# A change to a kernel

A Trainium2 kernel in Tile. Each change is traced through the code before it is run; then its result is given, and at the end why.

## The inputs

From the reference program:

~~~python
D_MODEL = 1024
BATCH = 1
SEQ = 512
DEPTH = 1
N_META = 16
D_FF = 2816
RET_HEADS = 4
RET_DK = 256
RET_DV = 512
RET_CHUNK = 128
ATT_HEADS = 8
ATT_DH = 128
IDX_HEADS = 8
IDX_DH = 64
TOPK_MAX = 256
DSA_QBLOCK = 32
ROPE_THETA = 10000.0
EPS = 1e-6
RET_QK = RET_HEADS * RET_DK
RET_V = RET_HEADS * RET_DV
ATT_W = ATT_HEADS * ATT_DH
IDX_Q = IDX_HEADS * IDX_DH
IN_SPLITS = (RET_QK, RET_QK, RET_V, RET_V, ATT_W, ATT_W, ATT_W, IDX_Q, IDX_DH, IDX_HEADS, D_MODEL, D_MODEL)
D_IN = sum(IN_SPLITS)
kernel_name = 'hybrid_retention_dsa_macaron'
_drawn_inputs = setup_inputs
def setup_inputs(seed: int = 0) -> dict:
    key = jax.random.key(seed)
    ks = jax.random.split(key, 16)
    f32 = jnp.float32
    def dense(k, fan_in, fan_out):
        return jax.random.normal(k, (DEPTH, fan_in, fan_out), f32) * fan_in ** -0.5
    def gain(k, shape):
        return 1.0 + 0.02 * jax.random.normal(k, shape, f32)
    return {
        'x': jax.random.normal(ks[0], (BATCH, SEQ, D_MODEL), f32),
        'meta_tokens': jax.random.normal(ks[1], (N_META, D_MODEL), f32),
        'ffn1_norm': gain(ks[2], (DEPTH, D_MODEL)),
        'ffn1_w_gate': dense(ks[3], D_MODEL, D_FF),
        'ffn1_w_up': dense(ks[4], D_MODEL, D_FF),
        'ffn1_w_down': dense(ks[5], D_FF, D_MODEL),
        'mix_norm': gain(ks[6], (DEPTH, D_MODEL)),
        'w_in': dense(ks[7], D_MODEL, D_IN),
        'w_ret_out': dense(ks[8], RET_V, D_MODEL),
        'w_att_out': dense(ks[9], ATT_W, D_MODEL),
        'w_mix_out': dense(ks[10], D_MODEL, D_MODEL),
        'ffn2_norm': gain(ks[11], (DEPTH, D_MODEL)),
        'ffn2_w_gate': dense(ks[12], D_MODEL, D_FF),
        'ffn2_w_up': dense(ks[13], D_MODEL, D_FF),
        'ffn2_w_down': dense(ks[14], D_FF, D_MODEL),
        'final_norm': gain(ks[15], (D_MODEL,)),
    }
def setup_inputs(seed=0):
    import zlib
    import numpy as np
    out = dict(_drawn_inputs(seed))
    spreads = {}
    factors = {'ffn1_norm': 5.001, 'mix_norm': 3.563, 'ffn2_norm': 7.467, 'final_norm': 2.86}
    for name, (base, spread) in spreads.items():
        noise = np.random.default_rng([zlib.crc32(name.encode()), seed]).standard_normal(out[name].shape)
        drawn = base * np.exp(spread * noise) if base else spread * noise
        out[name] = __import__('jax').numpy.asarray(drawn.astype(out[name].dtype))
    for name, factor in factors.items():
        out[name] = (out[name] * factor).astype(out[name].dtype)
    return out
~~~

## The kernel

This version passes the check below. Parts that the changes do not touch are left out, as marked.

~~~python
import math
from contextlib import ExitStack
import numpy as np
import concourse.bass as bass
import concourse.tile as tile
from concourse import mybir
from concourse.masks import make_identity
from concourse._compat import with_exitstack
F32 = mybir.dt.float32
F32R = mybir.dt.float32r
AF = mybir.ActivationFunctionType
ALU = mybir.AluOpType
PSUM = bass.MemoryType.PSUM
DRAM = bass.MemoryType.DRAM
P = 128
D = 1024
KD = D // P
S = 512
NM = 16
T = S + NM
TX = 576
WPAD = 64
TH = T // 2
XO = 48
FF = 2816
NF = FF // P
# ... lines 27 to 68 left out
def kernel_body(ctx: ExitStack, tc: tile.TileContext, x, meta, g1, wg1, wu1, wd1, gm,
                      w_in, w_ro, w_ao, w_mo, g2, wg2, wu2, wd2, gf, rope, decay, causal, out):
# ... lines 71 to 73 left out
    wg1, wu1, wd1, w_in = wg1[0], wu1[0], wd1[0], w_in[0]
    w_ro, w_ao, w_mo = w_ro[0], w_ao[0], w_mo[0]
    wg2, wu2, wd2 = wg2[0], wu2[0], wd2[0]
    ctx.enter_context(tc.manual_schedule(engines={mybir.EngineType.PE}))
    def pool(name, bufs=1, space=None, side=None):
        kw = {} if space is None else {"space": space}
        if side is not None:
            kw["side"] = side
        return tc.tile_pool(name=name, bufs=bufs, reuse_waits="tile", **kw)
    cpool = ctx.enter_context(tc.tile_pool(name="cpool", bufs=1))
    xpool = ctx.enter_context(tc.tile_pool(name="xpool", bufs=1))
    wpool = ctx.enter_context(tc.tile_pool(name="wpool", bufs=2))
    dpool = ctx.enter_context(tc.tile_pool(name="dpool", bufs=1, space=DRAM))
# ... lines 87 to 95 left out
    def split(src, hi, lo, eng=nc.vector):
        nc.scalar.activation(hi, src, AF.Copy)
        eng.tensor_tensor(lo, src, hi.bitcast(F32), ALU.subtract)
    def split_gain(src, gain, hi, lo):
        ins = nc.scalar.activation(hi, src, AF.Identity, scale=gain)
        nc.vector.scalar_tensor_tensor(lo, src, gain, hi.bitcast(F32), ALU.mult, ALU.subtract)
        return ins
    w_at = [8]
    def load_w(src, nk, n):
        raw = wpool.tile([P, 2048], F32, tag="raw", name="raw", bufs=2)
        v = raw[:, : nk * n].rearrange("p (k c) -> p k c", k=nk)
        nc.sync.dma_start(v, src.rearrange("(k p) c -> p k c", p=P))
        return v
    def split_w(v, eng=nc.vector):
        nk, n = v.shape[1], v.shape[2]
        hi = wpool.tile([P, 1024 + WPAD], F32R, tag="whi", name="whi", bufs=3)[:, w_at[0] :]
        lo = wpool.tile([P, 1024 + WPAD], F32R, tag="wlo", name="wlo", bufs=3)[:, w_at[0] :]
        hv = hi[:, : nk * n].rearrange("p (k c) -> p k c", k=nk)
        lv = lo[:, : nk * n].rearrange("p (k c) -> p k c", k=nk)
        split(v, hv, lv, eng)
        return hv, lv
    def mm3(outs, w, xs, nk, first=True, last=True, onto=False, between=()):
        wh, wl = w
        for k in range(nk):
# ... lines 120 to 123 left out
            for i, (a, b) in enumerate(((wh, xh), (wh, xl), (wl, xh))):
                for o, sl in outs:
                    nc.tensor.matmul(o, a[:, k, :], b[:, sl], start=first and k == 0 and i == 0,
                                     stop=last and k == nk - 1 and i == 2, skip_group_check=onto)
    class Cols:
        def __init__(self, src, c0, n, nk=KD, step=2):
            self.src, self.c0, self.n, self.nk, self.step = src, c0, n, nk, step
# ... lines 131 to 133 left out
        def next(self):
# ... lines 135 to 137 left out
            if j == 0:
                n = min(self.step, self.n - i) * P
                c = self.c0 + i * P
                self.raw = load_w(self.src[: self.nk * P, c : c + n], self.nk, n)
# ... lines 142 to 168 left out
    def rstd_of(col, n, dim, dst, sp, psum, tail):
# ... lines 170 to 172 left out
        r = sp.tile([P, 5], F32, tag="rcol", name="rcol", bufs=2)
        nc.gpsimd.tensor_tensor(r[:, :nb], ms[:, :nb], mhalf[:, :nb], ALU.pow)
        yield True
        yield True
        diag, hi, lo = (tmp() for _ in range(3))
        hi, lo = hi.bitcast(F32R), lo.bitcast(F32R)
        nc.vector.tensor_tensor(diag[:, :S].rearrange("p (b c) -> p b c", b=4),
                                ident.unsqueeze(1).to_broadcast([P, 4, P]),
                                r[:, :4].unsqueeze(2).to_broadcast([P, 4, P]), ALU.mult)
        if n > S:
            nc.vector.tensor_scalar(diag[:, S:n], ident[:, tail : tail + n - S], r[:, 4:5], None, ALU.mult)
        split(diag[:, :n], hi[:, :n], lo[:, :n])
        ps = psum()
        for c0 in range(0, n, S):
            cs = slice(c0, min(c0 + S, n))
            for i, part in enumerate((hi, lo)):
                nc.tensor.matmul(ps[:, cs], ones_r, part[:, cs], start=i == 0, stop=i == 1)
        nc.scalar.activation(dst, ps[:, :n], AF.Copy)
        yield False
    def wide(n):
        return -(-n // 64) * 64
    def add_square(h, ssum, first, tpool, n=T, bufs=2, eng=nc.gpsimd):
        if first:
            nc.scalar.activation(ssum[:, :n], h, AF.Square)
        else:
            sq = tpool.tile([P, wide(n)], F32, tag="sq", name="sq", bufs=bufs)
            nc.scalar.activation(sq[:, :n], h, AF.Square)
            eng.tensor_tensor(ssum[:, :n], ssum[:, :n], sq[:, :n], ALU.add)
    R = cpool.tile([P, T], F32, name="R", tag="R", bufs=2)
    late = {}
    ssum2 = cpool.tile([P, T], F32, name="ssum2", tag="ssum2")
    hd = dpool.tile([KD, P, S], F32, name="hd")
    vst = dpool.tile([6, P, 4, 4, P], F32, name="vst")
    vd = dpool.tile([6, 2, P, P], F32, name="vd")
    fq = dpool.tile([P, 4, S], F32, name="fq")
# ... lines 208 to 220 stand in the diff
        nc.gpsimd.memset(p.tile([P, n], F32, tag=f"gap{n}", name="gap"), 0.0)
    gap(cpool, 8)
    xlast = cpool.tile([P, KD, 32], F32, name="xlast")
    nc.gpsimd.memset(xlast, 0.0)
    def in_two(src, hi, lo):
        nc.scalar.activation(hi, src, AF.Copy)
        return lambda: nc.vector.tensor_tensor(lo, src, hi.bitcast(F32), ALU.subtract)
    def in_two_by_dma(src, hi, lo):
        nc.scalar.activation(hi, src, AF.Copy)
        nc.scalar.activation(lo, src, AF.Copy, scale=-1.0)
        return lambda: nc.gpsimd.dma_start(lo, src, accum_op=ALU.add)
    BUSY = {mybir.EngineType.PE, mybir.EngineType.Activation, mybir.EngineType.DVE}
    def steps_through(steps, ahead=None):
        ws = {}
        def pre(i):
            if i < len(steps):
                steps[i][0]()
        def upper(i):
            if i < len(steps):
                v = steps[i][1]()
                if isinstance(v, tuple):
                    ws[i] = v
                    return
                n, c = v.shape[1:]
                at = (*steps[i], w_at[0])[3]
                hi, lo = (wpool.tile([P, 1024 + WPAD], F32R, tag=t, name=t, bufs=3)[:, at : at + n * c]
                          .rearrange("p (k c) -> p k c", k=n) for t in ("whi", "wlo"))
                ws[i] = (hi, lo, (in_two, in_two_by_dma)[len(steps[i]) > 4](v, hi, lo))
        def lower(i):
            if i < len(steps):
                ws[i][2]()
        for i in range(4):
            pre(i)
        for i in range(2):
# ... lines 255 to 259 left out
        while i < len(steps):
            while begun <= i + (ahead or [4])[0]:
# ... lines 262 to 264 left out
            steps[i][2](ws.pop(i)[:2], lambda: lower(i + 2))
            yield
            i += 1
    class Sevens:
        def __init__(self, n, width, wg, wu):
            self.n, self.th, self.width, self.wg, self.wu = n, n // 2, width, wg, wu
            self.one, self.two = slice(0, n // 2), slice(n // 2, n)
# ... lines 272 to 281 left out
        spill = {}
# ... lines 283 to 287 left out
        def hidden(self, f, src, which=(0, 1)):
            hid = self.hid
            if f not in hid:
                h, l = (self.hidp.tile([P, 2, self.width], F32R, tag=f"h{c}{f // 2 % 3}", name=f"h{c}")[:, :, : self.n]
# ... lines 292 to 295 left out
            return in_two(src, *(hid[f, 2] if len(which) == 2 else hid[f + which[0]]))
        def spare(self, c, name):
            return self.hidp.tile([P, 2, self.width], F32, tag=f"h{c}2", name=name)[:, :, : self.n]
# ... lines 299 to 303 left out
        def quarter(self, r, c):
            return self.xn[r - 1][:, :, (self.one, self.two)[c - 1]]
# ... lines 306 to 320 left out
        def split_x(self, ks, sl):
            for k in ks:
                split(self.xn[k // 4][:, k % 4, sl], *(t[:, sl] for t in xs(k)))
        def moving(self, name):
# ... lines 325 to 327 left out
            k0, sl = {"B11": (0, self.one), "B21": (4, self.one), "B22": (4, self.two)}[name]
# ... lines 329 to 388 left out
        def pair_steps(self, f, soon):
            d, th = {}, self.th
            def take_gate(i, ps, other):
# ... lines 392 to 394 left out
                if other is not None:
# ... lines 396 to 398 left out
                elif i == 2:
                    self.behind.append(lambda: nc.scalar.activation(st[:, 2], ps[:, :th], AF.Silu))
                elif i == 3:
                    nc.scalar.activation(st[:, 3], g[:, 3], AF.Silu)
            def take_up(i, ps, other):
# ... lines 404 to 407 left out
                if other is not None:
# ... lines 409 to 414 left out
                elif soon:
                    nc.vector.tensor_tensor(u[:, 2], ps[:, :th], st[:, 2], ALU.mult)
                    self.hidden(f, tiles[:, 1], (1,))()
                else:
                    nc.scalar.activation(u[:, 2], ps[:, :th], AF.Copy)
                    nc.vector.tensor_tensor(u, u, st, ALU.mult)
                    if f in self.spill:
                        self.spill[f](u)
# ... lines 423 to 432 left out
    fp = f1s.enter_context(pool("f1"))
    later = ExitStack()
    if True:
# ... lines 436 to 471 left out
        def load_first(raw, i, ks):
            src = wg1[:, i * P : (i + 1) * P].rearrange("(k p) c -> p k c", p=P)
            nc.sync.dma_start(raw[:, ks], src[:, ks])
        first_raw = [wpool.tile([P, 2048], F32, tag="raw", name="raw", bufs=2)[:, : KD * P]
                     .rearrange("p (k c) -> p k c", k=KD) for _ in range(2)]
        lo, hi = slice(0, 4), slice(4, 8)
        for cs, ks in zip(half, (lo, hi)):
            for b in range(2):
                load_x(b, cs)
            load_first(first_raw[0], 0, ks)
# ... lines 482 to 488 left out
        def turned(h, ks):
# ... lines 490 to 492 left out
            for i, k in enumerate(ks):
# ... lines 494 to 496 left out
            return ps, hs, w, ks
        def taken(t, i):
            ps, hs, w, ks = t
            xh, xl = xs(ks[i])
            split_gain(ps[:, i * w : (i + 1) * w], gains[:, 0, ks[i] : ks[i] + 1], xh[:, hs], xl[:, hs])
        def kept(t, on_act):
            ps, hs, w, ks = t
            n = len(ks)
            k = slice(ks[0] % 4, ks[-1] % 4 + 1, 2) if n > 1 else slice(ks[0] % 4, ks[0] % 4 + 1)
            dst = hT4[ks[0] // 4][:, k, hs]
# ... lines 507 to 511 left out
        def new_w():
            return [wpool.tile([P, 1024 + WPAD], F32R, tag=n, name=n, bufs=3)[:, w_at[0] : w_at[0] + 1024]
                    .rearrange("p (k c) -> p k c", k=KD) for n in ("whi", "wlo")]
        def gate_part(i, h, ks, which=(0, 1, 2)):
            o, sl = halves(pss[i], CUT0)[0][h]
            w = first_ws[i]
            for k in ks:
                xh, xl = xs(k)
                for j in which:
# ... lines 521 to 530 left out
        with tc.manual_schedule(engines={mybir.EngineType.PE, mybir.EngineType.Activation, mybir.EngineType.DVE}):
# ... lines 532 to 538 left out
            def weights(i, ks):
                split(first_raw[i][:, ks], first_ws[i][0][:, ks], first_ws[i][1][:, ks])
# ... lines 541 to 543 left out
            weights(0, lo)
# ... lines 545 to 553 left out
            weights(0, hi)
# ... lines 555 to 617 left out
        hidp = hids.enter_context(pool("hid"))
        s1 = Sevens(T, TX, wg1, wu1)
        s1.hidp = hidp
        s1.token_sums(ttp)
        one, two = s1.one, s1.two
# ... lines 623 to 629 left out
        with tc.manual_schedule(engines=BUSY):
# ... lines 631 to 647 left out
            s1.sums = s1.rooms = wss.enter_context(pool("ws", 1, side="right"))
# ... lines 649 to 675 left out
        def down(f0, nf, taken_by, order=range(KD), load=load_w):
            raws = {}
            steps = []
            for c in order:
                def pre(c=c):
                    if c % 2 == 0:
                        raws[c] = load(wd1[f0 * P : (f0 + nf) * P, c * P : (c + 2) * P], nf, 2 * P)
                def src(c=c):
                    return raws[c // 2 * 2][:, :, c % 2 * P : (c % 2 + 1) * P]
                def run(w, lower, c=c):
                    ps = [s1.bank("psd")[:, :TH] for _ in range(2)]
                    mm3([(ps[0], one), (ps[1], two)], w, lambda k: s1.hid[f0 + k], nf)
                    lower()
                    s1.catch_up()
                    for p_, sl in zip(ps, (one, two)):
                        nc.vector.scalar_tensor_tensor(hT[c][:, sl], p_, 0.5, hT[c][:, sl], ALU.mult, ALU.add)
                    taken_by(c)
                    s1.next_sum4()
                steps.append((pre, src, run))
            return steps
# ... lines 696 to 698 left out
        def finish(c, half):
            sl = (one, two)[half]
            h, gain, begins = hT[c][:, sl], gains[:, 1, c : c + 1], c == 4 * half
            d = {}
            def upper():
                if (c < 4) == (half == 0):
                    new_x(c, XO)
                xh, total = xs(c)[0][:, sl], late["s"][:, sl]
# ... lines 707 to 710 left out
            def lower():
                xh, xl = (t[:, sl] for t in xs(c))
                total = late["s"][:, sl]
# ... lines 714 to 719 left out
        def turn(tags):
            tags.append(tags.pop(0))
            return tags[-1]
        room_tags, part_tags, raw_tags = ["hh2", "hl2"], ["hh0", "hl0", "hh2", "hl2"], ["R", "ssum2", "R"]
        def one_row(tag):
            return cpool.tile([P, T], F32, tag=tag, name="hraw", bufs=2 if tag == "R" else 1)
        def spill1(f, u):
            k = (f - F0) // 2
            all4 = hidp.tile([P, 2, TX], F32, tag=turn(room_tags), name="ts")[:, :, :T].rearrange("p a (b t) -> p a b t", b=2)
# ... lines 729 to 735 left out
        blocks = {}
# ... lines 737 to 740 left out
        def bring_two(k):
            total, other = one_row("R")[:, :S], one_row("ssum2")[:, :S]
            for t in (total, other):
                in_order(t, wrows1[0][:, k, C2])
            pool_order(total, wrows1[1][:, k, C2], accum_op=ALU.add)
            return [total, other]
        def bring_first(k):
            t = hidp.tile([P, S], F32, tag="wq", name="wq")
            pool_order(t, wrows1[0][:, k, C1])
            return [t]
        def sums1(k):
            total, other, first = blocks["now"]
# ... lines 753 to 757 left out
        def bring_next(k):
            blocks["now"] = bring_two(k + 1)
            pool_order(wx1[3, :, k + 1, :], wrows1[1][:, k + 1, C1])
        def next_first(k):
            if k:
                blocks["now"] += bring_first(k)
        def nothing(k):
            pass
        s1.spill = {f: (lambda u, f=f: s1.behind.append(lambda: spill1(f, u))) for f in range(F0, F1, 2)}
        s1.extra = [lambda k=k, do=do: do(k) for k in range(8) for do in (next_first, nothing, sums1, bring_next)][:31]
        unit, ahead, streams = {}, [4], {}
        def load_row(src, nk, n):
            v = unit["p"].tile([P, T], F32, tag="xr", name="raw", bufs=6)[:, : nk * n].rearrange("p (k c) -> p k c", k=nk)
# ... lines 771 to 776 left out
        def product1(tag, src, which, pool_of, taken, onto=None):
            steps, ws = [], []
            for j in range(4):
                d = {}
                def pre(j=j, d=d, ws=ws):
                    if j % 2 == 0:
                        t = unit["p"].tile([P, 2048], F32, tag="wr", name="raw", bufs=2) if (tag, j) in SPARE_W else \
                            wpool.tile([P, 2048], F32, tag="raw", name="raw", bufs=2)
                        ws.append(t.rearrange("p (k c) -> p k c", k=4))
                    d["w"] = ws[j // 2][:, j % 2 * 2 : j % 2 * 2 + 2]
                    in_order(d["w"], src[:, 2 * j : 2 * j + 2, :])
                    first = tag == "X" or (tag == "Z" and j < 2)
                    d["x"] = one_row(turn(raw_tags)) if first else unit["p"].tile([P, T], F32, tag="xr", name="raw", bufs=6)
                    in_order(d["x"].rearrange("p (k t) -> p k t", k=2), hx1[which, :, 2 * j : 2 * j + 2, :])
                def upper(d=d):
                    hi, lo = (wpool.tile([P, 1024 + WPAD], F32R, tag=t, name=t, bufs=3)[:, w_at[0] :][:, : 2 * S]
                              .rearrange("p (k c) -> p k c", k=2) for t in ("whi", "wlo"))
                    lower_w = in_two(d["w"], hi, lo)
                    xp = hidp.tile([P, 2, TX], F32R, tag=turn(part_tags), name="xp")[:, :, :T]
                    lower_x = in_two(d["x"], xp[:, 0], xp[:, 1])
                    d["xp"] = xp.rearrange("p a (k t) -> p a k t", k=2)
                    return hi, lo, lambda: (lower_w(), lower_x())
                def run(w, lower, j=j, d=d):
                    if j == 0 and onto is None:
                        streams[tag] = [unit[pool_of].tile([P, S], F32, tag="bank", name=f"ps{tag}")[:, :TH] for _ in range(4)]
                    if (tag, j) == ("Q", 0):
                        ahead[0] = 4
                    pss = streams[onto or tag]
                    h, l = (d["xp"][:, i] for i in range(2))
                    first, last = j == 0 and onto is None, j == 3
                    parts = [finish(*i) for i in FINISHED.get((tag, j), ())]
                    begun = 2 - len(parts)
                    for c in range(4):
                        for k in range(2):
                            for i, (a, m) in enumerate(((w[0], h), (w[0], l), (w[1], h))):
                                nc.tensor.matmul(pss[c], a[:, k, c * P : (c + 1) * P], m[:, k, :],
                                                 start=first and k == 0 and i == 0, stop=last and k == 1 and i == 2,
                                                 skip_group_check=onto is not None)
                        if c == 0:
                            lower()
                        if last:
# ... lines 818 to 826 left out
        def added1(*to):
            def taken(c, ps):
                for half, right in to:
                    h = hT[4 * right + c][:, (one, two)[half]]
                    nc.vector.scalar_tensor_tensor(h, ps, 0.5, h, ALU.mult, ALU.add)
            return taken
        def begin_sums(c):
            if c == 0:
                late["R"] = cpool.tile([P, T], F32, name="R2", tag="R", bufs=2)
                late["s"] = cpool.tile([P, T], F32, name="ssum2", tag="ssum2")
# ... lines 837 to 845 left out
        steps = down(0, 4, keep_sums)
        for f in range(F0, NF, 2):
            steps += s1.pair_steps(f, False)
        n_busy = len(steps)
        steps += product1("X", wrows1[0][:, :, C1], 0, "A", added1((0, 0)))
        steps += product1("Z", wrows1[1][:, :, C1], 2, "B", added1((0, 0)))
        steps += down(F1, 2, begin_sums, load=load_row)
# ... lines 853 to 856 left out
        steps += product1("Q", wrows1[1][:, :, C2], 7, "A", last_taken)
        dv = {}
        first, second = slice(0, 2 * P), slice(2 * P, 4 * P)
        def enter_mixer():
# ... lines 861 to 867 left out
            dv["norm"] = rstd_steps(late["s"], T, D, late["R"], fp, lambda: mm_tile("psn"))
# ... lines 869 to 879 left out
        def normed_out(i):
            ps, r = early_ps[i], late["R"][:, early[i][1]]
# ... lines 882 to 892 left out
        def with_norm(ks):
            for k in ks:
                nc.vector.scalar_tensor_tensor(hT[k], hT[k], gains[:, 1, k : k + 1], late["R"], ALU.mult, ALU.mult)
# ... lines 896 to 905 left out
        def split_xn(ks, sl):
            for k in ks:
                split(hT[k][:, sl], *(t[:, sl] for t in xs(k)))
        def early_step(i):
# ... lines 910 to 914 left out
            def run(w, lower):
# ... lines 916 to 919 left out
                elif i == 4:
# ... lines 921 to 998 left out
        class Values:
# ... lines 1000 to 1009 left out
            def sums(self, n, j):
# ... lines 1011 to 1017 left out
                elif n == 3:
# ... lines 1019 to 1049 left out
            def steps(self, nxt, beside):
# ... lines 1051 to 1053 left out
                def step(i):
                    n, name, bank_ = self.PRODUCTS[i // 2]
                    j, onto = i % 2 * 2, i // 2 in (2, 4, 5, 6)
# ... lines 1057 to 1059 left out
                    def run(w, lower):
# ... lines 1061 to 1066 left out
                        for t in range(2):
                            for k in range(2):
                                xh, xl = self.tokens(name, j + k, t)
                                for m, (a, b) in enumerate(((xh, w[0]), (xl, w[0]), (xh, w[1]))):
                                    nc.tensor.matmul(d[bank_][t], a, b[:, k, :], start=not onto and j + k + m == 0,
                                                     stop=j + k == 3 and m == 2, skip_group_check=onto)
# ... lines 1073 to 1118 left out
        blocks["now"] = bring_two(0) + bring_first(0)
        pool_order(wx1[3, :, 0, :], wrows1[1][:, 0, C1])
        pipe = steps_through(steps, ahead)
        with tc.manual_schedule(engines=BUSY):
# ... lines 1123 to 1151 left out
            s1.split_x(range(4, 8), two)
# ... lines 1153 to 1158 left out
            ahead[0] = 6
            bankst.close()
            for name in "AB":
                unit[name] = bankst.enter_context(pool(f"f1{name}", 4, PSUM))
# ... lines 1163 to 1165 left out
    w_at[0] = 0
# ... lines 1167 to 1172 left out
    def rope_swap(ps, cos, sin, half, n, eng=nc.gpsimd):
        a, b = tmp(), tmp()
        av, bv = a[:, :n], b[:, :n]
        for r in range(0, P, 2 * half):
            lo, hi = slice(r, r + half), slice(r + half, r + 2 * half)
            nc.scalar.activation(bv[hi], ps[lo], AF.Copy)
            nc.scalar.activation(bv[lo], ps[hi], AF.Copy)
# ... lines 1180 to 1183 left out
    def index_steps():
# ... lines 1185 to 1189 left out
        for j in (3, 2, 1):
            n = P * (j + 1)
            for h0 in range(0, IH, 2):
# ... lines 1193 to 1195 left out
                for i, (a, b) in enumerate(((qh, ikh), (qh, ikl), (ql, ikh))):
                    for ps, r in zip(pair, (0, 64)):
                        nc.tensor.matmul(ps[:, :n], a[r : r + 64, qs], b[r : r + 64, :n], start=i == 0, stop=i == 2)
                rels = [tmp() for _ in pair]
                for rel, ps in zip(rels, pair):
# ... lines 1201 to 1225 left out
        src = vst[i].rearrange("p c b d -> p c (b d)")
# ... lines 1227 to 1264 left out
    if True:
# ... lines 1266 to 1295 left out
        def index_keys(i):
# ... lines 1297 to 1300 left out
            elif i == 1:
# ... lines 1302 to 1344 left out
        def decayed(h):
# ... lines 1346 to 1348 left out
            for kb in range(5):
# ... lines 1350 to 1352 left out
                ks = slice(kb * P, kb * P + kn)
                for k in range(2):
                    for i, (a, b) in enumerate(((rk[k][0], rq[k][0]), (rk[k][0], rq[k][1]), (rk[k][1], rq[k][0]))):
                        nc.tensor.matmul(ps[:kn, :n], a[:, ks], b[:, KQ[kb] :],
# ... lines 1357 to 1405 left out
        def norm_diag(h):
            d = heads[h]
            diag = tmp()[:, :S]
            d["diag"] = hi, lo = [tmp()[:, :S].bitcast(F32R) for _ in range(2)]
            TT(diag.rearrange("p (b c) -> p b c", b=4), ident.unsqueeze(1).to_broadcast([P, 4, P]),
               d["rcol"][:, :4].unsqueeze(2).to_broadcast([P, 4, P]), ALU.mult)
            return in_two(diag, hi, lo)
# ... lines 1413 to 1432 left out
        def tiles(key, src, c0, n, nk=KD, width=P):
            def one(i):
                def pre():
                    if i % 2 == 0:
                        m = min(2, n - i) * width
                        raws[key, i] = load_w(src[: nk * P, c0 + i * width : c0 + i * width + m], nk, m)
# ... lines 1439 to 1446 left out
        def proj(name, sl, between, behind):
            def run(w, lower):
                if sl is None:
# ... lines 1450 to 1457 left out
        def steps_of(tiles_, runs, *how):
            return [(*t, r, 0, *how) for t, r in zip(tiles_, runs)]
        THREE = ((2, pair), (4, pair), (7, pair))
        def gates_of(h):
# ... lines 1462 to 1468 left out
            def behind_1(ps):
# ... lines 1470 to 1473 left out
                elif h > 1:
                    two_normed_parts(p, 0)
            def behind_2(ps):
# ... lines 1477 to 1479 left out
                elif h > 1:
                    two_normed_parts(p, 2)
            def behind_3(ps):
# ... lines 1483 to 1487 left out
                    picks["steps"] = select_steps()
                elif h == 1:
# ... lines 1490 to 1501 left out
            elif h:
                some_picks = (3, lambda: pick(1))
                inside = [(sums,), (spread,), (some_picks,), (some_picks,)]
            runs = [proj("psrg", REAL, i, b) for i, b in zip(inside, (behind_0, behind_1, behind_2, behind_3))]
# ... lines 1506 to 1699 left out
    def bring_blocks(k):
        ts = []
        for tag, (half, cs) in zip(("R", "R", "ssum2", "score3"), BLOCKS):
            ts.append(block_room(tag))
            tc.keep_in_program_order(nc.sync.dma_start(ts[-1], wrows[half][:, k, cs]))
        return ts
    def block_sums(k, *ts):
        for i, (to, x, y, op) in enumerate(BLOCK_SUMS):
            tc.keep_in_program_order(nc.vector.tensor_tensor(ts[to], ts[x], ts[y], op))
            nc.sync.dma_start(wx[i, :, k, :], ts[to])
    def out_tile(ps):
        w = ao_cols.next()
        mm3([(ps, slice(0, S))], w, lambda k: ao_parts[k], KD - 1, onto=True)
# ... lines 1713 to 1716 left out
    with pool("ao") as ao:
        vo = [ao.tile([P, AH, S], F32R, tag=f"vo{i}", name="vo") for i in range(2)]
        ao_parts = [(vo[0][:, c, :], vo[1][:, c, :]) for c in range(AH)]
        with pool("at") as at:
# ... lines 1721 to 1811 left out
            for h in range(AH):
                more = h + 1 < AH
                scores(q, k)
                if h > 1:
                    block_sums(h - 2, *blocks)
                    blocks = bring_blocks(h - 1)
# ... lines 1818 to 1834 left out
                if h == 1:
                    blocks = bring_blocks(0)
# ... lines 1837 to 1842 left out
        mgp = mgs.enter_context(pool("mgp", 1, side="right"))
        mg = []
        with pool("ou") as ou:
            tp.update(pool=ou, bufs=3)
            sa = []
            for c in range(2):
                t = ou.tile([P, S], F32, tag="gate", name="gate", bufs=1)
                nc.scalar.dma_start(t, gd[c])
                gate_acc(c, t)
            n_left = ga.at
            while ga.at < ga.n:
                sa.append(gate_a(sm_tile("psga")))
            psats = [out_tile_ends(*a) for a in psats]
            for c in range(KD):
                if c < len(psats):
                    ps = psats[c]
                else:
                    w = ao_cols.next()
                    ps = sm_tile("psat")
                    mm3([(ps, slice(0, S))], w, lambda k: ao_parts[k], KD)
                if c < n_left:
                    t = ou.tile([P, S], F32, tag="sa", name="sa", bufs=3)
                    nc.scalar.dma_start(t, gd[KD + c])
                else:
                    t = sa[c - n_left]
                nc.vector.scalar_tensor_tensor(t, t, 1.0, ps, ALU.add, ALU.mult)
                if c in doubled:
                    nc.vector.tensor_tensor(t, t, acc_r[c], ALU.add)
                else:
                    nc.vector.scalar_tensor_tensor(t, t, 0.5, acc_r[c], ALU.mult, ALU.add)
                mh = mgp.tile([P, S], F32R, tag=f"mh{c}", name="mh")
                ml = mgp.tile([P, S], F32R, tag=f"ml{c}", name="ml")
                if c in doubled:
                    nc.scalar.activation(mh, t, AF.Copy, scale=0.5)
                    nc.vector.scalar_tensor_tensor(ml, t, 0.5, mh.bitcast(F32), ALU.mult, ALU.subtract)
# ... lines 1878 to 1887 stand in the diff
    hTok = [hpool.tile([P, D], F32, tag=f"hTok{b}", name=f"hTok{b}") for b in range(4)]
    ssum3 = hpool.tile([P, S], F32, tag="ssum3", name="ssum3")
    R3 = hpool.tile([P, S], F32, tag="R3", name="R3")
    s2 = Sevens(S, S, wg2, wu2)
    s2.sums = ctx.enter_context(pool("sums2", 1))
    with pool("om") as ou:
        tp.update(pool=ou, bufs=3)
        def to_tokens(c, hc):
            ps = sm_tile("psht")
            for b in range(4):
                nc.tensor.transpose(ps[:, b * P : (b + 1) * P], hc[:, b * P : (b + 1) * P], ident)
            for b in range(4):
                nc.scalar.activation(hTok[b][:, c * P : (c + 1) * P], ps[:, b * P : (b + 1) * P], AF.Copy)
        cols = Cols(w_mo, 0, KD)
        pend = None
        for c in range(KD):
            hc = ou.tile([P, S], F32, tag="hc", name="hc", bufs=4)
            nc.scalar.dma_start(hc, hd[c])
            w = cols.next()
            ps = sm_tile("psmo")
            mm3([(ps, slice(0, S))], w, lambda k: mg[k], KD)
            if pend:
                to_tokens(*pend)
            nc.vector.tensor_tensor(hc, ps, hc, ALU.add)
            h, l = new_x(c)
            if c % 4 == 0:
                s2.new_scaled()
            xc = s2.xn[c // 4][:, c % 4, :]
            nc.scalar.activation(xc, hc, AF.Identity, scale=gains[:, 2, c : c + 1])
            split(xc, h[:, :S], l[:, :S])
            add_square(hc, ssum3, c == 0, ou, S)
            pend = (c, hc)
        last_tokens = lambda a=pend: to_tokens(*a)
        RS = slice(0, S)
        norm = rstd_steps(ssum3, S, D, R3, ou, lambda: sm_tile("psn"))
# ... lines 1923 to 1937 left out
    R = R3
    mixps.close()
    with pool("hid2") as hidp, ExitStack() as later:
        s2.hidp, s2.banks = hidp, later.enter_context(pool("f2ps", 8, PSUM))
        s2.token_sums(later.enter_context(pool("tt2")))
        s2.rooms = later.enter_context(pool("rooms2"))
        one, two = s2.one, s2.two
# ... lines 1945 to 1980 left out
        def products(ps, b, k, w, j, first, last, onto=False):
            h, l = s2.hid[k]
            bs = slice(b * P, (b + 1) * P)
            for i, (a, m) in enumerate(((h, w[0]), (h, w[1]), (l, w[0]))):
                nc.tensor.matmul(ps, a[:, bs], m[:, j, :], start=first and i == 0, stop=last and i == 2,
                                 skip_group_check=onto)
        def down(f0, nf, n, taken_by):
            d = {}
            steps = []
            for at in range(n):
                c, k0 = divmod(at * 2, nf)
                def pre(at=at, c=c, k0=k0):
                    if at % 2 == 0:
                        d["raw"] = wpool.tile([P, 2048], F32, tag="raw", name="raw", bufs=2).rearrange("p (k c) -> p k c", k=4)
                    d[at] = d["raw"][:, at % 2 * 2 : at % 2 * 2 + 2]
                    rows = slice((f0 + k0) * P, (f0 + k0 + 2) * P)
                    nc.sync.dma_start(d[at], wd2[rows, c * S : (c + 1) * S].rearrange("(k p) c -> p k c", p=P))
                def run(w, lower, c=c, k0=k0):
                    if k0 == 0:
                        d["ps"] = [s2.bank("psd") for _ in range(4)]
                    for b in range(4):
                        for k in range(k0, k0 + 2):
                            products(d["ps"][b], b, f0 + k, w, k - k0, k == 0, k == nf - 1)
                        if b == 1:
                            lower()
                            s2.catch_up()
                    if k0 == nf - 2:
                        for b in range(4):
                            add_sums(b, slice(c * S, (c + 1) * S), d["ps"][b])
                            taken_by(b, c)
                    s2.next_sum4()
                steps.append((pre, lambda at=at: d[at], run))
            return steps, d
        def keep(b, c):
            pass
        fin = {}
        def square_sum(b, i, cs):
            junk = fin["p"].tile([P, 512], F32, tag="junk", name="junk", bufs=2)
            nc.scalar.activation(junk[:, : cs.stop - cs.start], hTok[b][:, cs], AF.Square,
                                 accum_out=fin["sums"][:, b, i : i + 1])
        def mean(b, i, last):
            at = fin["sums"][:, b, i : i + 1]
            nc.vector.tensor_scalar(at, at, 1.0 / D, fin["sums"][:, b, i - 1 : i] if i else EPS, ALU.mult, ALU.add)
            if last:
                r = fin["p"].tile([P, 1], F32, tag="fr", name="fr", bufs=4)
                nc.gpsimd.tensor_tensor(r, at, mhalf[:, 0:1], ALU.pow)
                return r
        def gain(b, cs):
            h = hTok[b][:, cs]
            nc.vector.tensor_tensor(h, h, fin["gfb"][:, cs], ALU.mult)
        def finish(b, i, cs, last=False):
            square_sum(b, i, cs)
            gain(b, cs)
            return mean(b, i, last)
        def leave(b, r):
            rows = slice(b * P, (b + 1) * P)
            nc.vector.tensor_scalar(hTok[b][:, :512], hTok[b][:, :512], r, None, ALU.mult)
            nc.sync.dma_start(out[rows, :512], hTok[b][:, :512])
            nc.scalar.activation(hTok[b][:, 512:], hTok[b][:, 512:], AF.Copy, scale=r)
            nc.scalar.dma_start(out[rows, 512:], hTok[b][:, 512:])
        room_tags, part_tags, raw_tags = ["hh2", "hl2"], ["hh0", "hl0", "hh2", "hl2"], [0, 1, 0, 2]
        def turn(tags):
            tags.append(tags.pop(0))
            return tags[-1]
        def spill(f, u):
            k = (f - F0) // 2
            ts = hidp.tile([P, 2, S], F32, tag=turn(room_tags), name="ts").rearrange("p a (b t) -> p (a b) t", b=2)
            for i, (a, b) in enumerate(((u[:, 1], u[:, 0]), (u[:, 3], ts[:, 0]), (u[:, 3], u[:, 1]), (u[:, 2], ts[:, 1]))):
# ... lines 2049 to 2055 stand in the diff
                return cpool.tile([P, T], F32, tag="R", name="hraw", bufs=2)[:, :S]
            if i == 1:
                return cpool.tile([P, T], F32, tag="ssum2", name="hraw")[:, :S]
            return hpool.tile([P, S], F32, tag="ssum3", name="hraw")
# ... lines 2060 to 2106 stand in the diff
                    for b in range(2):
                        add_sums(2 * half + b, cs, pss[b])
            return taken
        def finished(half, i, cs, last=False):
            rs = {}
            for b in (2 * half, 2 * half + 1):
                behind.append(lambda b=b: rs.update({b: finish(b, i, cs, last)}))
            if last:
                for b in (2 * half, 2 * half + 1):
                    behind.append(lambda b=b: leave(b, rs[b]))
        def lower_left_done(pss):
            added((1, C1))(pss)
            finished(1, 0, C1)
        def lower_half_done(pss):
            added((1, C2), (0, C2))(pss)
            finished(1, 1, C2, True)
        def upper_left_done(pss):
            added((0, C1))(pss)
            finished(0, 0, C1)
        steps = down(0, 4, 4, keep)[0]
        for f in range(F0, NF, 2):
# ... lines 2128 to 2134 stand in the diff
        steps += product("V", wx[1], 6, lower_half_done, "X")
# ... lines 2136 to 2142 stand in the diff
            next(pipe)
            nc.vector.tensor_tensor(pr[:, 0, :], psus[0], st[0], ALU.mult)
            lower = s2.hidden(2, pr[:, 0, :], (0,))
            s2.add_t(4, s2.quarter(2, 1), s2.ts[2])
            lower()
            next(pipe)
            next(pipe)
            nc.vector.tensor_tensor(pr[:, 1, :], psus[1], st[1], ALU.mult)
            s2.hidden(2, pr[:, 1, :], (1,))()
            next(pipe)
            s2.split_t(3)
            for k in range(KD):
                new_x(k)
            s2.split_x(range(4), one)
            next(pipe)
            s2.split_x(range(4, 8), one)
            next(pipe)
            s2.split_x(range(4, 8), two)
            s2.split_t(4)
            for _ in range(n_busy - 3):
                next(pipe)
            later.close()
            fp = fin["p"] = later.enter_context(pool("f2"))
            ends = later.enter_context(pool("f2px", 2, PSUM))
            s2.banks = ends
            next(pipe)
            s2.banks = later.enter_context(pool("f2pe", 6, PSUM))
            next(pipe)
            gfb = fin["gfb"] = fp.tile([P, D], F32, tag="gfb", name="gfb")
            nc.sync.dma_start(gfb, gf.partition_broadcast(P))
            fin["sums"] = fp.tile([P, 4, 4], F32, tag="sums", name="sums")
            ahead[0] = 8
            for _ in pipe:
                pass
# ... lines 2177 to 2186 stand in the diff
            square_sum(0, 1, C2)
            r0 = mean(0, 1, True)
            gain(0, C2)
            for cs, at in zip(quarters, ats):
                add_sums(1, at, pss[1][:, cs])
            for i, at in enumerate(ats):
                square_sum(1, 1 + i, at)
            leave(0, r0)
            mean(1, 1, False)
            gain(1, ats[0])
            r1 = mean(1, 2, True)
            rows = slice(P, 2 * P)
            for cs in quarters:
                nc.scalar.activation(hTok[1][:, cs], hTok[1][:, cs], AF.Copy, scale=r1)
                nc.scalar.dma_start(out[rows, cs], hTok[1][:, cs])
            a, b = (hTok[1][:, at] for at in ats)
            nc.vector.tensor_scalar(a, a, r1, None, ALU.mult)
            nc.sync.dma_start(out[rows, ats[0]], a)
            nc.vector.scalar_tensor_tensor(b, b, r1, fin["gfb"][:, ats[1]], ALU.mult, ALU.mult)
            nc.sync.dma_start(out[rows, ats[1]], b)
_INS = ["x", "meta_tokens", "ffn1_norm", "ffn1_w_gate", "ffn1_w_up", "ffn1_w_down", "mix_norm", "w_in",
        "w_ret_out", "w_att_out", "w_mix_out", "ffn2_norm", "ffn2_w_gate", "ffn2_w_up", "ffn2_w_down",
        "final_norm"]
_OUTS = [((1, 512, 1024), "float32")]
def kernel(**inputs):
    import concourse.bacc as _bacc
    from concourse.bass_utils import run_bass_kernel_spmd as _run
    nc = _bacc.Bacc("TRN2", target_bir_lowering=False, num_devices=1)
    arrays, args = {}, []
    given = {name: np.ascontiguousarray(inputs[name]) for name in _INS}
    given.update(_constants())
    for name, a in given.items():
        arrays[f"in_{name}_dram"] = a
        args.append(nc.dram_tensor(f"in_{name}_dram", a.shape, mybir.dt.from_np(a.dtype), kind="ExternalInput").ap())
    for i, (shape, dtype) in enumerate(_OUTS):
# ... lines 2222 to 2227 left out
~~~

## The check

Each version is built for the chip and then run in the instruction-level simulator with its race detector on. The run must end, and the outputs must be finite and agree with the reference within bounds. A version can fail by a data race, a semaphore race, a deadlock, NaN or inf, wrong values, a read of memory that it has not written, or a refusal by the build. The simulator fills memory that was never written with NaN and refuses most reads of bytes that still belong to an earlier tile. Tile gives a tile its slot at its first write; tiles of one tag take their slots in the order in which the code first writes them, while other ready work may be reordered; a deadlock over slots is found when the kernel is built.

## Change 1, to the kernel above

~~~diff
--- before.py
+++ after.py
@@ -208,13 +208,14 @@
     fs = dpool.tile([P, 4, S], F32, name="fs")
     fk = dpool.tile([2, P, T], F32, name="fk")
     gd = dpool.tile([2 * KD, P, S], F32, name="gd")
-    hx = dpool.tile([8, P, 8, S // 2], F32, name="hx")
-    wx = dpool.tile([4, P, 8, S], F32, name="wx")
+    hx = dpool.tile([8, P, 9, S // 2], F32, name="hx")
+    wx = dpool.tile([4, P, 9, S], F32, name="wx")
     hx1 = dpool.tile([8, P, 8, TH], F32, name="hx1")
     wx1 = dpool.tile([4, P, 8, S], F32, name="wx1")
     F0, F1 = 4, 20
     C1, C2 = slice(0, S), slice(S, D)
-    wrows1, wrows = (w[F0 * P : F1 * P, :].rearrange("(k two p) c -> two p k c", two=2, p=P) for w in (wd1, wd2))
+    wrows1, wrows = (w[F0 * P : f1 * P, :].rearrange("(k two p) c -> two p k c", two=2, p=P)
+                     for w, f1 in ((wd1, F1), (wd2, NF)))
     BLOCK_SUMS = ((1, 2, 1, ALU.add), (2, 0, 2, ALU.subtract), (0, 1, 0, ALU.subtract), (3, 3, 0, ALU.subtract))
     BLOCKS = ((0, C1), (1, C2), (0, C2), (1, C1))
     def gap(p, n):
@@ -1878,10 +1879,10 @@
                 else:
                     split(t, mh, ml)
                 mg.append((mh, ml))
-                if c in (1, 4):
-                    block_sums(6 + c // 4, *blocks)
-                    if c == 1:
-                        blocks = bring_blocks(7)
+                if c in (1, 4, 6):
+                    block_sums({1: 6, 4: 7, 6: 8}[c], *blocks)
+                    if c < 6:
+                        blocks = bring_blocks(7 + c // 4)
     rtabs.close()
     f1s.close()
     hpool = ctx.enter_context(pool("hpool", 1))
@@ -2049,7 +2050,7 @@
                 nc.gpsimd.tensor_tensor(ts[:, i], a, b, ALU.subtract)
             for i, t in enumerate((u, ts)):
                 nc.gpsimd.dma_start(hx[4 * i : 4 * i + 4, :, k, :].rearrange("o p t -> p o t"), t)
-        s2.spill = {f: (lambda u, f=f: spill(f, u)) for f in range(F0, F1, 2)}
+        s2.spill = {f: (lambda u, f=f: spill(f, u)) for f in range(F0, NF, 2)}
         def part_raw():
             i = turn(raw_tags)
             if i == 0:
@@ -2060,47 +2061,53 @@
         streams, ahead, behind = {}, [4], []
         def product(tag, src, which, taken, onto=None):
             steps, ws = [], []
-            for j in range(4):
-                d = {}
+            for j in range(5):
+                d = {"nk": 2 if j < 4 else 1}
                 def pre(j=j, d=d, ws=ws):
-                    late = ahead[0] > 4
-                    if j % 2 == 0:
+                    late, nk = ahead[0] > 4, d["nk"]
+                    ks = slice(2 * j, 2 * j + nk)
+                    if j == 4:
+                        ws.append(fin["p"].tile([P, S], F32, tag="wr1", name="raw", bufs=2).rearrange("p (k c) -> p k c", k=1))
+                    elif j % 2 == 0:
                         t = fin["p"].tile([P, 2048], F32, tag="wr", name="raw", bufs=4) if late else \
                             wpool.tile([P, 2048], F32, tag="raw", name="raw", bufs=2)
                         ws.append(t.rearrange("p (k c) -> p k c", k=4))
-                    d["w"] = ws[j // 2][:, j % 2 * 2 : j % 2 * 2 + 2]
-                    nc.sync.dma_start(d["w"], src[:, 2 * j : 2 * j + 2, :])
-                    d["x"] = fin["p"].tile([P, S], F32, tag="xr", name="hraw", bufs=8) if late else part_raw()
-                    nc.sync.dma_start(d["x"].rearrange("p (k t) -> p k t", k=2), hx[which, :, 2 * j : 2 * j + 2, :])
+                    d["w"] = ws[j // 2][:, j % 2 * 2 : j % 2 * 2 + nk]
+                    nc.sync.dma_start(d["w"], src[:, ks, :])
+                    x_at = fin["p"].tile([P, S], F32, tag="xr", name="hraw", bufs=8) if late else part_raw()
+                    d["x"] = x_at[:, : nk * 2 * P]
+                    nc.sync.dma_start(d["x"].rearrange("p (k t) -> p k t", k=nk), hx[which, :, ks, :])
                 def upper(d=d):
-                    hi, lo = (wpool.tile([P, 1024 + WPAD], F32R, tag=t, name=t, bufs=3)[:, w_at[0] :][:, : 2 * S]
-                              .rearrange("p (k c) -> p k c", k=2) for t in ("whi", "wlo"))
+                    nk = d["nk"]
+                    hi, lo = (wpool.tile([P, 1024 + WPAD], F32R, tag=t, name=t, bufs=3)[:, w_at[0] :][:, : nk * S]
+                              .rearrange("p (k c) -> p k c", k=nk) for t in ("whi", "wlo"))
                     lower_w = in_two(d["w"], hi, lo)
-                    xp = hidp.tile([P, 2, S], F32R, tag=turn(part_tags), name="xp")
+                    xp = hidp.tile([P, 2, S], F32R, tag=turn(part_tags), name="xp")[:, :, : nk * 2 * P]
                     lower_x = in_two(d["x"], xp[:, 0], xp[:, 1])
-                    d["xp"] = xp.rearrange("p a (k t) -> p a k t", k=2)
+                    d["xp"] = xp.rearrange("p a (k t) -> p a k t", k=nk)
                     return hi, lo, lambda: (lower_w(), lower_x())
                 def run(w, lower, j=j, d=d):
                     if j == 0 and onto is None:
                         streams[tag] = [s2.bank(f"ps{tag}") for _ in range(2)]
                     pss = streams[onto or tag]
                     for b in range(2):
-                        half_product(pss[b], d, w, b, j == 0 and onto is None, j == 3, onto is not None)
+                        half_product(pss[b], d, w, b, j == 0 and onto is None, j == 4, onto is not None)
                         if b == 0:
                             lower()
                             s2.catch_up()
                             if behind:
                                 behind.pop(0)()
-                    if j == 3:
+                    if j == 4:
                         taken(pss)
                 steps.append((pre, upper, run, d))
             return steps
         def half_product(ps, d, w, b, first, last, onto, cs=slice(0, S)):
             h, l = (d["xp"][:, i, :, b * P : (b + 1) * P] for i in range(2))
-            for k in range(2):
+            nk = d["nk"]
+            for k in range(nk):
                 for i, (a, m) in enumerate(((h, w[0]), (h, w[1]), (l, w[0]))):
                     nc.tensor.matmul(ps[:, cs], a[:, k, :], m[:, k, cs], start=first and k == 0 and i == 0,
-                                     stop=last and k == 1 and i == 2, skip_group_check=onto)
+                                     stop=last and k == nk - 1 and i == 2, skip_group_check=onto)
         def added(*to):
             def taken(pss):
                 for half, cs in to:
@@ -2128,7 +2135,6 @@
             steps += s2.pair_steps(f, False)
         n_busy = len(steps)
         steps += product("X", wrows[0][:, :, C1], 0, added((0, C1)))
-        steps += down(F1, 2, 2, keep)[0]
         steps += product("Y", wx[0], 4, added((1, C2)))
         steps += product("U", wx[2], 5, added((1, C1)), "X")
         steps += product("W", wx[3], 3, lower_left_done, "Y")
@@ -2136,7 +2142,7 @@
         steps += product("Z", wrows[1][:, :, C1], 2, upper_left_done)
         last = product("Q", wrows[1][:, :, C2], 7, None)
         held = []
-        steps += last[:2] + [(*t[:2], lambda w, lower: held.append(w)) for t in last[2:]]
+        steps += last[:3] + [(*t[:2], lambda w, lower: held.append(w)) for t in last[3:]]
         pipe = steps_through([t[:3] for t in steps], ahead)
         with tc.manual_schedule(engines=BUSY):
             next(pipe)
@@ -2177,10 +2183,10 @@
             assert not behind
             pss = streams["Q"]
             quarters = (slice(0, 256), slice(256, 512))
-            for d, w in zip((last[2][3], last[3][3]), held):
+            for d, w in zip((last[3][3], last[4][3]), held):
                 half_product(pss[0], d, w, 0, False, w is held[1], False)
             for cs in quarters:
-                for d, w in zip((last[2][3], last[3][3]), held):
+                for d, w in zip((last[3][3], last[4][3]), held):
                     half_product(pss[1], d, w, 1, False, w is held[1], cs.start > 0, cs)
             ats = [slice(S + cs.start, S + cs.stop) for cs in quarters]
             add_sums(0, C2, pss[0])
~~~

### Trace

1. The hunks, in order.
- `hx` and `wx` get nine k entries instead of eight. `wrows` now spans rows F0 to NF of `wd2`; `wrows1` keeps F1.
- The mixer output loop brings and sums a ninth weight block, touching tags R, R, ssum2, score3 and `wx[..., 8, :]`.
- `s2.spill` covers f = 20, touching tags hh2/hl2 and `hx[..., 8, :]`.
- `product` has five steps; the fifth has nk = 1, a new tag `wr1` (2 x [P, 512] F32) in `fin["p"]`, and narrower slices of whi, wlo and xp.
- `half_product` loops over `d["nk"]`.
- `down(F1, 2, 2, keep)` is removed for FFN2.
- The held tail of Q moves from steps 2, 3 to steps 3, 4.

2. Shapes of the row view. F0*P = 512 and NF*P = 2816 give 2304 rows = 9 * 2 * 128, so `(k two p)` yields k = 9. For `wd1`, 512 to 2560 is 2048 rows, k = 8, matching `wx1` and `hx1`, which stay at 8. Hidden blocks 4 to 21 are now all in the seven-product form, and blocks 0 to 3 stay in `down(0, 4, 4, keep)`. The removed `down` covered 20 and 21, so every block is counted once.

3. Ninth weight block. In the head loop, h = 7 does `block_sums(5)` and `bring_blocks(6)`. Then c = 1 sums 6 and brings 7 + 0 = 7; c = 4 sums 7 and brings 7 + 1 = 8; c = 6 sums 8 and brings nothing. Every k from 0 to 8 is written once in all four `wx[i]`. The slots for block 8 are taken after `block_sums(7)` is written, so the earlier readers precede the new tiles in code. The body of `block_room` is left out. The same tags were already brought at c = 1 and used until c = 4 inside the same `with pool("ou")`, and nothing printed between c = 4 and c = 6 first-writes any of them. Closed on the printed lines.

4. Ninth hidden block. For f = 20, `k = (f - F0) // 2` is 8, inside `hx`. `if f in self.spill: self.spill[f](u)` comes right after `tensor_tensor(u, u, st)`, so `u` is complete. Room tags alternate hh2, hl2, so k = 8 takes hh2. `hidden(20)` would have used tag 10 % 3 = 1, hh1/hl1; its only printed reader was the removed `down(F1, ...)`.

5. Is `hx[..., 8, :]` written before X step 4 reads it? X step j has index n_busy + j. `while begun <= i + (ahead or [4])[0]` with ahead 4 traces pre(n_busy + 4) at the top of iteration i = n_busy, after run(n_busy - 1). That run is the last of pair 20. `take_up` spills directly; only the gate's silu is shown going to `behind`. Could the take itself be deferred to `catch_up` in X's first run? Likely not, and then the spill is traced first, and the DRAM tile dependency orders the load behind the gpsimd DMA.

6. Does `fin["p"]` exist when X step 4 asks for `wr1`? The passing version needed it only when late; the new `if j == 4` needs it at ahead 4. The printed nexts before `later.close()` number seven plus n_busy - 3. The first X run must follow the close, since X takes its two banks from `ends`, which has exactly 2, and Y and later ones from `f2pe`. The surplus of four nexts fits yields in the left-out opening (lines 255 to 259), where two steps are begun. So the close follows run(n_busy - 1), and pre(n_busy + 4) runs inside the next `next(pipe)`, after `fp = fin["p"] = ...`. It closes.

7. Transition to ahead 8. The second next (i = n_busy + 1) traces pre(n_busy + 5), now Y step 0, still at ahead 4. It takes a wpool `raw` tile and `part_raw()`. Six part_raw calls return 0, 1, 0, 2, 0, 1.
- X4 reuses R from X0, whose lower was emitted in run(n_busy - 2).
- Y0 reuses ssum2 from X1, whose lower was emitted in run(n_busy - 1).
- The third `raw` tile replaces X0/X1's, whose readers are likewise already emitted.
- Y1 then fills columns 2:4 of Y0's raw tile through `ws[0]`.
No slot waits on an instruction written later.

8. Slots later. `xr` has 8: pre(i + 8) replaces a step no later than i, whose lower was written in run(i - 2). `wr` has 4, two per product, so reuse is ten steps back when all are late. `wr1` has 2, also ten steps back. For xp, X0 hh0, X1 hl0, X2 hh2, X3 hl2, X4 hh0: X2's upper is written in iteration n_busy, after spill 20 first writes hh2. The wait on that spill's DMA points backwards only. No cycle.

9. Operands of step 4. `ws[2]` is the third append, sliced [:, 0:1] to [P, 1, 512]. `src[:, 8:9, :]` and `hx[which, :, 8:9, :]` give [P, 1, 512] and [P, 1, 256]. `x_at[:, :256]` matches `xp[:, 0]` of width 256. The matmul takes a [P, 128] stationary and a [P, 512] moving operand, one PSUM bank of fp32, as the Trainium skill's PSUM page permits. All 256 columns read from xp are written.

10. Accumulation. Start occurs only at j = 0 with onto None; stop at j = 4, k = 0. U and V continue X, W continues Y, without start. The skill's PSUM page says a start clears bits for the whole bank on the quadrants written; no second group starts in these banks meanwhile. Banks after X: Y 2, Z 2, Q 2, exactly the six of `f2pe`.

11. The tail. Q runs j = 0, 1, 2; steps 3 and 4 are held. Lowers for 3 and 4 are called from runs 1 and 2, so both weight pairs and xp are whole. `held[1]` belongs to step 4, and `half_product` uses each d's nk, 2 then 1. whi/wlo have 3 buffers and no later split takes them.

12. `assert not behind`. W adds 2, popped during V; V adds 4, popped in Z's five steps; Z adds 2, popped in Q's three runs. Empty at the end.

13. Space. `wr1` adds 4096 bytes per partition to `f2`, opened after tt2 and rooms2 are freed. The printed part of f2 is gfb 4096, wr 32768, xr 16384, junk 4096 plus small tiles. Sizes of sums2 and part of cpool and xpool are left out, so the total cannot be formed; this stays a residual risk of a refusal.

14. Weighing. No printed line yields a fault. The riskiest new access is X step 4's load of `hx[0, :, 8:9, :]` together with its `wr1` tile, closed by `while begun <= i + (ahead or [4])[0]`, which places both after pair 20's spill and after `fin["p"]` is set. What remains open is the unsummed 4 KiB. The forecast is a pass.

Verdict before the run: it passes the check (chance of passing: 77 in 100).

### Result

The version passed the check.

## Why change 1 passed

A near version produced NaN or inf:

~~~text
NonfiniteError: wx_90 has 65536 nan elements, 50%
~~~

From that version to this one:

~~~diff
--- before.py
+++ after.py
@@ -1881,5 +1881,5 @@
                 mg.append((mh, ml))
                 if c in (1, 4, 6):
-                    block_sums((6, 7, 8)[c // 2 - c // 6], *blocks)
+                    block_sums({1: 6, 4: 7, 6: 8}[c], *blocks)
                     if c < 6:
                         blocks = bring_blocks(7 + c // 4)
~~~

The riskiest place is the ninth weight block. Products Y, U, V and W read `wx[i]` for all k from 0 to 8, so `block_sums` must run once for each k with the matching `blocks`.

The line `block_sums({1: 6, 4: 7, 6: 8}[c], *blocks)` does this. At c = 1 it writes 6 and brings block 7; at c = 4 it writes 7 and brings 8; at c = 6 it writes 8. The head loop covers up to k = 5.

The near version indexed `(6, 7, 8)[c // 2 - c // 6]`. This gives entry 0 at c = 1, but 2 - 0 = 2 at c = 4 and 3 - 1 = 2 at c = 6. Block 7's sums therefore went into `wx[:, :, 8, :]`, were overwritten there by block 8's, and `wx[:, :, 7, :]` was never written.

Step j = 3 of a product reads `src[:, 6:8, :]`, which is 128 * 2 * 512 = 131072 elements. One k is 65536 of them, exactly the "65536 nan elements, 50%" of the message. The message names `wx` but not the load, so j = 3 is likely, on the count.

The deciding rule, that unwritten memory holds NaN, comes from the check; the index arithmetic comes from the code.

On a chip. No chip run of this version is shown, and a pass in the simulator leaves that open.

The trace in hindsight. Step 3 decided it: it evaluated the index at c = 1, 4 and 6 and found every k written once, which is precisely what the near version lost. 

Steps 3, 5 and 6 rested partly on left-out lines: the body of `block_room`, when the take of the up product (`take_up`, which spills) is run, and the yields at the start of `steps_through`. Step 6 fitted "surplus of four nexts" to unseen yields, which is an inference.

The pass settles that `fin["p"]` exists when `wr1` is first asked for, that the extra 4096 bytes of `wr1` fit, and that no slot cycle arises. The trace named no fault.

To carry over. When a block loop gains an entry and its index is computed from a sparse set of trip numbers, evaluate the index at every trip and check that each slot of the DRAM buffer read later is written once, with its own data.
